# A change to a kernel

A Trainium2 kernel in Tile. Each change is traced through the code before it is run; then its result is given, and at the end why.

## The inputs

From the reference program:

~~~python
D_MODEL = 1024
BATCH = 1
SEQ = 256
DEPTH = 2
CTX_LEN = 256
GRID_W = 64
NORM_EPS = 1e-6
LRU_WIDTH = D_MODEL
LRU_BLOCKS = 16
LRU_BLOCK_W = LRU_WIDTH // LRU_BLOCKS
CONV_WIDTH = 4
RGLRU_C = 8.0
GLA_HEADS = 4
GLA_DK = D_MODEL // 2 // GLA_HEADS
GLA_DV = D_MODEL // GLA_HEADS
GLA_GATE_RANK = 16
GLA_TAU = 16.0
GLA_CHUNK = 64
ATT_HEADS = 8
ATT_KV_HEADS = 2
ATT_GROUP = ATT_HEADS // ATT_KV_HEADS
HEAD_DIM = 128
Q_BLOCK = 128
ROPE_THETA = 10000.0
ROPE_AXIS_DIM = HEAD_DIM // 2
D_FF = 4 * D_MODEL
N_BRANCHES = 3
BRANCH_WIDTH = D_MODEL
PROJ_WIDTHS = (LRU_WIDTH, LRU_WIDTH,
               GLA_HEADS * GLA_DK, GLA_HEADS * GLA_DK, GLA_HEADS * GLA_DV, GLA_HEADS * GLA_DV, 2 * GLA_GATE_RANK,
               ATT_HEADS * HEAD_DIM, ATT_KV_HEADS * HEAD_DIM, ATT_KV_HEADS * HEAD_DIM,
               N_BRANCHES * D_MODEL)
PROJ_SPLITS = tuple(sum(PROJ_WIDTHS[:i + 1]) for i in range(len(PROJ_WIDTHS) - 1))
D_PROJ = sum(PROJ_WIDTHS)
~~~

The reference program's inputs, by name, type and shape:

~~~text
x: float32 [1, 256, 1024]
c: float32 [1, 1024]
ctx: float32 [1, 256, 1024]
c_ctx: float32 [1024]
mod_w: float32 [2, 1024, 6144]
mod_b: float32 [2, 6144]
norm1_g: float32 [2, 1024]
norm2_g: float32 [2, 1024]
w_in: float32 [2, 1024, 9760]
conv_w: float32 [2, 4, 1024]
conv_b: float32 [2, 1024]
lru_a_w: float32 [2, 2, 16, 64, 64]
lru_a_b: float32 [2, 2, 1024]
lru_x_w: float32 [2, 2, 16, 64, 64]
lru_x_b: float32 [2, 2, 1024]
lru_lambda: float32 [2, 2, 1024]
gla_gate_w: float32 [2, 2, 16, 512]
gla_gate_b: float32 [2, 2, 512]
gla_norm_g: float32 [2, 256]
q_norm_g: float32 [2, 128]
k_norm_g: float32 [2, 128]
w_branch: float32 [2, 3, 1024, 1024]
w_out: float32 [2, 1024, 1024]
mlp_w1: float32 [2, 1024, 4096]
mlp_w2: float32 [2, 4096, 1024]
~~~

## The kernel

This version passes the check below. Parts that the changes do not touch are left out, as marked.

~~~python
from contextlib import ExitStack, nullcontext
import concourse.bass as bass
import concourse.tile as tile
from concourse import mybir
from concourse._compat import with_exitstack
F32 = mybir.dt.float32
F32R = mybir.dt.float32r
U32 = mybir.dt.uint32
AF = mybir.ActivationFunctionType
ALU = mybir.AluOpType
PSUM = bass.MemoryType.PSUM
D = 1024
KT = 8
T = 512
EPS = 1e-6
# ... lines 16 to 22 stand in the diff
E_KC, E_QC, E_O, E_NEW, E_DEC, E_K, E_V, E_KT, E_PT, E_XP = "V", "S", "S", "S", "G", "S", "S", "V", "V", "S"
# ... lines 24 to 32 stand in the diff
O_AQ, O_AK, O_AV, O_BG = 5152, 6176, 6432, 6688
PCOLS = {}
_n = 0
for _name, _w in (("n1", 8), ("n2", 8), ("modb", 48), ("cw", 32), ("cb", 8), ("ab", 16), ("xb", 16),
                  ("lam", 16), ("gb", 8), ("gng", 2), ("qg", 1), ("kg", 1)):
    PCOLS[_name] = (_n, _n + _w)
    _n += _w
NPAR = _n
def weight_order(l):
    o = []
    o += [("in", O_LY + 128 * i) for i in range(8)]
    o += [("in", O_LX + 128 * i) for i in range(8)]
    def head(h):
        return ([("in", O_GK + 128 * h), ("in", O_GQ + 128 * h)]
                + [("tok", O_GV + 256 * h, j) for j in range(2)]
                + [("in", O_GR + 256 * h), ("in", O_GR + 256 * h + 128)])
    def merge(b, i):
        return [("br", b, i), ("in", O_BG + 1024 * b + 128 * i)]
    for h in range(2):
        o += head(h)
    for i in range(4):
        o += merge(0, i)
# ... lines 55 to 77 left out
def trunk_kernel(ctx: ExitStack, tc: tile.TileContext, out: bass.AP, d: dict):
    nc = tc.nc
    V, S, G, P = nc.vector, nc.scalar, nc.gpsimd, nc.tensor
    const = ctx.enter_context(tc.tile_pool(name="const", bufs=1))
    wraw = ctx.enter_context(tc.tile_pool(name="wraw", bufs=WRB))
    wsp = ctx.enter_context(tc.tile_pool(name="wsp", bufs=WSPB))
    hp = ctx.enter_context(tc.tile_pool(name="hp", bufs=1))
    yp = ctx.enter_context(tc.tile_pool(name="yp", bufs=2))
    bigp = ctx.enter_context(tc.tile_pool(name="bigp", bufs=1))
    lp = ctx.enter_context(tc.tile_pool(name="lp", bufs=1))
    t2 = ctx.enter_context(tc.tile_pool(name="t2", bufs=NT2))
    t1 = ctx.enter_context(tc.tile_pool(name="t1", bufs=NT1))
    g2 = ctx.enter_context(tc.tile_pool(name="g2", bufs=G2B))
    sm = ctx.enter_context(tc.tile_pool(name="sm", bufs=2))
    ps_mm = ctx.enter_context(tc.tile_pool(name="ps_mm", bufs=PMM, space=PSUM))
    ps_mx = ctx.enter_context(tc.tile_pool(name="ps_mx", bufs=8 - PMM, space=PSUM))
    def tmp():
        return t2.tile([128, 512], F32, name="t2")
    def gtmp():
        return g2.tile([128, 512], F32, name="g2")
    def tmp1(dt=F32, shape=(128, 256)):
        return t1.tile(list(shape), dt, name="t1")
    def rsqrt(dst, src, scale, eps):
        n = src.shape[-1]
        V.tensor_scalar(dst, src, scale, eps, op0=ALU.mult, op1=ALU.add)
        G.tensor_tensor(dst, dst, mhalf[:, :n], op=ALU.pow)
    def cp(e):
        return {"V": V.tensor_copy, "S": S.copy, "G": G.tensor_copy}[e]
    def mx():
        return ps_mx.tile([128, 512], F32, name="mx")
    ident = const.tile([128, 128], F32, name="ident")
# ... lines 109 to 111 left out
    cs = const.tile([128, KT, 32], F32, name="cs")
    ones = const.tile([128, 128], F32, name="ones")
    meanc = const.tile([128, 1], F32, name="meanc")
    epsc = const.tile([128, 1], F32, name="epsc")
# ... lines 116 to 124 left out
    pick = const.tile([128, 2, 32], F32, name="pick")
# ... lines 126 to 128 left out
    def pc(l, name, a=0, n=None):
        lo, hi = PCOLS[name]
        return par[:, l, lo + a:hi if n is None else lo + a + n]
    th = const.tile([128, KT, 2], F32, name="th")
    S.activation(th, c8, AF.Tanh, scale=0.5)
    V.scalar_tensor_tensor(th, th, 1.0, c8, op0=ALU.add, op1=ALU.mult)
    V.tensor_scalar(cs[:, :, 0:2], th, 0.5, None, op0=ALU.mult)
    def load_x():
        x = bigp.tile([128, KT, T], F32, name="big")
        for k in range(0, KT, 2):
            nc.sync.dma_start(x[:, k:k + 2, :], d["xt"][:, k:k + 2, :])
        return x
    x1 = load_x()
    nc.sync.dma_start(par, d["par"])
    order = {(l,) + w: i for i, (l, w) in enumerate((l, w) for l in range(NL) for w in weight_order(l))}
    def weight(*key, hi=None, lo=None, ahead=AHEAD):
        with tc.high_priority(ahead):
            r = wraw.tile([128, 1024], F32, name="wraw")
            nc.sync.dma_start(r, d["wt"][order[key]])
            wh = wsp.tile([128, 1024], F32R, name="wh")
            wl = wsp.tile([128, 1024], F32R, name="wl")
            if hi == "V":
                V.tensor_copy(wh, r)
            else:
# ... lines 153 to 176 stand in the diff
        V.tensor_tensor(lo, src, hi.bitcast(F32), op=ALU.subtract)
    modT = [lp.tile([128, 48, 2], F32, name=f"modT{l}") for l in range(NL)]
    def mod_cols(l, n, terms, nk, dsts):
        ps = mx()
# ... lines 181 to 206 stand in the diff
                        S.activation(a, t, AF.Copy, scale=c)
                    elif b:
                        V.scalar_tensor_tensor(a, t, c, a, op0=ALU.mult, op1=ALU.add)
# ... lines 210 to 219 stand in the diff
        if u < 2:
            nc.sync.dma_start(t, src.rearrange("p k (h c) -> p k h c", h=2)[:, :, :, 256 * h:256 * h + 256])
        else:
            nc.sync.dma_start(t.rearrange("p k h c -> p k (h c)"), src[:, :, 512 * h:512 * h + 512])
# ... lines 224 to 230 stand in the diff
        acc = tmp()
        S.activation(acc[:, :n], x[:, 0, c0:c1], AF.Square)
        for k in range(1, KT):
            sq = tmp()
            S.activation(sq[:, :n], x[:, k, c0:c1], AF.Square)
            V.tensor_tensor(acc[:, :n], acc[:, :n], sq[:, :n], op=ALU.add)
        ps = mx()
        for t in range(nt):
            P.matmul(ps[:, t:t + 1], acc[:, 128 * t:128 * t + 128], meanc, start=True, stop=True)
        rs = sm.tile([128, 4], F32, name="rs")
        rsqrt(rs[:, :nt], ps[:, :nt], 1.0 / D, EPS)
        pb = mx()
        for t in range(nt):
            dg = tmp1()
            V.tensor_scalar(dg[:, :128], ident, rs[:, t:t + 1], None, op0=ALU.mult)
            P.matmul(pb[:, 128 * t:128 * t + 128], ones, dg[:, :128], start=True, stop=True)
        sb = tmp()
        S.copy(sb[:, :n], pb[:, :n])
        return pb, sb
    def norm_mul(l, which):
        a = sm.tile([128, 8, 2], F32, name="amul")
        g = pc(l, "n1" if which == 1 else "n2").unsqueeze(2).to_broadcast([128, 8, 2])
        return (hp.tile([128, KT, T], F32R, name="hh"), hp.tile([128, KT, T], F32R, name="hl"), a, g)
    def norm_apply(l, which, x, c0, c1, st, hn, ks):
        n = c1 - c0
        sh0, sc0 = (0, 8) if which == 1 else (24, 32)
        hh, hl, a, g = hn
# ... lines 258 to 278 left out
    st = norm_stats(x1, 0)
# ... lines 280 to 290 left out
    S.activation(la, la, AF.Exp, scale=-1.0)
    V.tensor_scalar(lb, la, 2.0, None, op0=ALU.add)
    V.reciprocal(lb, lb)
    V.tensor_tensor(la, la, lb, op=ALU.mult)
    V.tensor_tensor(lb, la, la, op=ALU.mult)
    V.tensor_scalar(lc, lb, 1.0 / 17, 1.0 / 15, op0=ALU.mult, op1=ALU.add)
    for n in (13, 11, 9, 7, 5, 3, 1):
        V.tensor_tensor(lc, lc, lb, op=ALU.mult)
        V.tensor_scalar(lc, lc, 1.0 / n, None, op0=ALU.add)
    V.tensor_tensor(lc, lc, la, op=ALU.mult)
    V.tensor_scalar(lam, lam, -1.0, 0.0, op0=ALU.mult, op1=ALU.max)
    V.scalar_tensor_tensor(lam, lc, 2.0, lam, op0=ALU.mult, op1=ALU.add)
# ... lines 303 to 305 left out
    lo_, _ = PCOLS["ab"]
    _, hi_ = PCOLS["xb"]
    V.tensor_scalar(habx, par[:, :, lo_:hi_], 0.5, None, op0=ALU.mult)
    for l in range(NL):
        last = l == NL - 1
        c0 = 256 if last else 0
        n0 = T - c0
        x = x1
        hh, hl = hn1[:2]
        if l == 0:
            nc.sync.dma_start(masks, d["masks"])
            nc.sync.dma_start(rmask, d["rmask"])
        def ytiles(tag):
            if last:
                y = yp.tile([128, KT, T], F32R, name="yp", tag=tag)
                return Tokens(y, 0), Tokens(y, 256)
            return (Tokens(yp.tile([128, KT, T], F32R, name="yh"), 0), Tokens(yp.tile([128, KT, T], F32R, name="yl"), 0))
        y1h, y1l = ytiles("yh")
        ge = {}
        ws_ = [yp.tile([128, 4, 2, T], F32, name="lru", tag=t) for t in ("yh", "yl")]
        ws_.append((yp if last else bigp).tile([128, 4, 2, T], F32, name="lru", tag="yl" if last else "big"))
        def gate_y(i):
            w = first[i] if l == 0 and i < 2 else weight(l, "in", O_LY + 128 * i, hi=E_LYH)
# ... lines 329 to 335 stand in the diff
            xp = t2.tile([128, 2, 260], F32, name="xp", tag="t2")
            G.memset(xp[:, :, 0:1], 0.0)
            G.memset(xp[:, :, 257:260], 0.0)
            cp(E_XP)(xp[:, :, 1:257], ps.rearrange("p (s t) -> p s t", s=2))
            xc3 = xc.rearrange("p (s t) -> p s t", s=2)
            V.tensor_scalar(xc3, xp[:, :, 0:256], pc(l, "cw", i, 1), pc(l, "cb", i, 1), op0=ALU.mult, op1=ALU.add)
# ... lines 342 to 347 stand in the diff
            nc.sync.dma_start(gw, d["lruw"][l, i])
            rt, tt, ix = (t[:, i % 4] for t in ws_)
# ... lines 350 to 358 stand in the diff
        def lru_decay(i):
            rt, tt, ix = (t[:, i % 4] for t in ws_)
            for dd in range(2):
                c2m = c2[:, l, 0, 8 * dd + i:8 * dd + i + 1]
                a2 = tmp()
                S.activation(rt[:, dd, :], rt[:, dd, :], AF.Exp, scale=c2m, bias=c2m)
                G.tensor_tensor(a2, rt[:, dd, :], rt[:, dd, :], op=ALU.mult)
                V.scalar_tensor_tensor(tt[:, dd, :], a2, 1.0, tt[:, dd, :], op0=ALU.add, op1=ALU.mult)
        def lru_scan(i):
            rt, tt, ix = (t[:, i % 4] for t in ws_)
            for dd in range(2):
                a, u, h = rt[:, dd, :], tt[:, dd, :], ix[:, dd, :]
                G.tensor_tensor(u, u, h, op=ALU.mult)
                if dd == 0:
                    V.tensor_tensor_scan(h, a, u, 0.0, op0=ALU.mult, op1=ALU.add)
                else:
                    V.tensor_tensor_scan(h[:, 255::-1], a[:, 255::-1], u[:, 255::-1], 0.0, op0=ALU.mult, op1=ALU.add)
                    V.tensor_tensor_scan(h[:, 511:255:-1], a[:, 511:255:-1], u[:, 511:255:-1], h[:, 0:1],
                                         op0=ALU.mult, op1=ALU.add)
            y = rt[:, 0, c0:]
            V.tensor_tensor(y, ix[:, 0, c0:], ix[:, 1, c0:], op=ALU.add)
            G.tensor_tensor(y, y, ge[i], op=ALU.mult)
            split_to(y1h[:, i, c0:], y1l[:, i, c0:], y)
        def gla_z():
            wz = tmp1(F32, (128, KT, 32))
            nc.sync.dma_start(wz, d["wz"][l])
            wzs = t2.tile([128, KT, 64], F32R, name="wzs", tag="t2")
            split_to(wzs[:, :, :32], wzs[:, :, 32:], wz)
            pz = mx()
            for k in range(KT):
                def hi():
                    P.matmul(pz[:64, :], wzs[:, k, :], hh[:, k, :], start=k == 0, stop=k == KT - 1)
                if k == 0:
                    hi()
                P.matmul(pz[:32, :], wzs[:, k, :32], hl[:, k, :], start=False, stop=False)
                if k:
                    hi()
            zt = tmp()
            zs = t2.tile([128, 512], F32R, name="zs", tag="t2")
            S.copy(zt[:32, :], pz[32:64, :])
            V.tensor_tensor(zt[:32, :], pz[:32, :], zt[:32, :], op=ALU.add)
            S.copy(zs[:32, :], zt[:32, :])
            S.copy(zs[64:96, :], zt[:32, :])
            V.tensor_tensor(zs[32:64, :], zt[:32, :], zs[:32, :].bitcast(F32), op=ALU.subtract)
            return zs
        def c64(t):
            return t.rearrange("p (c t) -> p c t", c=8)
        def gla_gates(h):
            gts = []
            eb = sm.tile([128, 2, 512], F32, name="eb", bufs=EBB)
            gwr = tmp1(F32, (128, 2, 128))
            nc.sync.dma_start(gwr[:96], d["glaw"][l, :, :, 128 * h:128 * h + 128])
            gws = tmp1(F32R, (128, 2, 128))
            S.copy(gws[:96], gwr[:96])
            V.tensor_tensor(gws[64:96], gwr[64:96], gws[64:96].bitcast(F32), op=ALU.subtract)
            for dd in range(2):
                pg = mx()
                P.matmul(pg, gws[:96, dd, :], zs[:96, :], start=True, stop=True)
                bz = pc(l, "gb", 4 * dd + h, 1)
                e, g = eb[:, dd, :], tmp()
                S.activation(e, pg, AF.Abs, bias=bz)
                V.tensor_scalar(g, pg, bz, 0.0, op0=ALU.add, op1=ALU.min)
                gts.append((e, g))
            S.activation(eb, eb, AF.Exp, scale=-1.0)
            S.activation(eb, eb, AF.Ln, bias=1.0)
            bs = []
            for dd, (e, g) in enumerate(gts):
                V.tensor_tensor(g, g, e, op=ALU.subtract)
                if dd == 0:
                    V.tensor_tensor_scan(e, rmask, g, 0.0, op0=ALU.mult, op1=ALU.add)
                else:
# ... lines 430 to 473 stand in the diff
            st = [[None] * 4 for _ in range(2)]
            pts, qhs = [], []
            for dd in range(2):
                b = c64(bs[dd])
                il, im = (63, 31) if dd == 0 else (0, 32)
                f0, f1 = (0, 1) if dd == 0 else (1, 0)
                bl = b[:, :, il:il + 1]
                bm = b[:, lo:, im:im + 1]
                e2, e1 = tmp(), tmp()
                V.tensor_tensor(c64(e2), bl.to_broadcast([128, 8, 64]), b, op=ALU.subtract)
                S.activation(e2, e2, AF.Exp, scale=1.0 / 16)
                S.activation(e1, bs[dd], AF.Exp, scale=1.0 / 16)
                e1p = e1.rearrange("p (t f c) -> p t f c", t=4, f=2)
                dec = sm.tile([128, 4, 2], F32, name="dec")
                cp(E_DEC)(dec, e1p[:, :, :, il])
                e2p = e2.rearrange("p (t f c) -> p t f c", t=4, f=2)
                kp = k_.rearrange("p (t f c) -> p t f c", t=4, f=2)
                qp = q_.rearrange("p (t f c) -> p t f c", t=4, f=2)
                kh = e2
                khp = kh.rearrange("p (t f c) -> p t f c", t=4, f=2)
                V.tensor_tensor(khp, kp, e2p, op=ALU.mult)
                kc = tmp1(F32, (128, 4, 64))
                cp(E_KC)(kc, khp[:, :, f0, :])
                V.tensor_tensor(khp[:, :, f0, :], kc, dec[:, :, f1].unsqueeze(2).to_broadcast([128, 4, 64]),
# ... lines 498 to 500 left out
                qh = e1
                qhp = qh.rearrange("p (t f c) -> p t f c", t=4, f=2)
                V.tensor_tensor(qhp[:, t0:], qp[:, t0:], e1p[:, t0:], op=ALU.mult)
                qc = tmp1(F32, (128, 4, 64))
                cp(E_QC)(qc[:, t0:], qhp[:, t0:, f1, :])
                V.tensor_tensor(qhp[:, t0:, f1, :], qc[:, t0:],
                                dec[:, t0:, f0].unsqueeze(2).to_broadcast([128, 4 - t0, 64]), op=ALU.mult)
                qhs.append(qh)
                em, en = tmp(), tmp()
                V.tensor_tensor(c64(em)[:, lo:], b[:, lo:], bm.to_broadcast([128, nq, 64]), op=ALU.subtract)
                S.activation(en[:, c0:], em[:, c0:], AF.Exp, scale=-1.0 / 16)
# ... lines 512 to 552 stand in the diff
            rs = sm.tile([128, 4], F32, name="grs")
            on = [tmp1() for _ in range(4 - t0)]
# ... lines 555 to 582 stand in the diff
            pg = gemm(weight(l, "in", O_BG + 1024 * b + 128 * i), hh, hl, c0)
            g = gtmp()
            S.activation(g[:, c0:], pg, AF.Tanh, scale=0.5)
            if b == 0:
                V.scalar_tensor_tensor(m[:, i, :], g[:, c0:], 1.0, pb, op0=ALU.add, op1=ALU.mult)
            else:
                V.scalar_tensor_tensor(g[:, c0:], g[:, c0:], 1.0, pb, op0=ALU.add, op1=ALU.mult)
# ... lines 590 to 600 stand in the diff
        nc.sync.dma_start(cst, d["ropec"])
        tab = [tmp().rearrange("p (a b c) -> p a b c", a=2, b=2) for _ in range(2)]
        for a in range(2):
            for b in range(2):
                V.tensor_tensor(tab[a][:, b], cst[:, b],
                                rt_[:, 2 * a + b:2 * a + b + 1, :].to_broadcast([128, 2, 128]), op=ALU.mult)
        def rope(dst, src, a, t):
            tw = tmp1()
            s3 = src.rearrange("p (h x) -> p h x", h=2)
            d3 = dst.rearrange("p (h x) -> p h x", h=2)
            s5 = src.rearrange("p (q f x) -> p q f x", q=4, f=2)
# ... lines 612 to 615 left out
            V.tensor_tensor(d3, s3, tab[a][:, 0, t].unsqueeze(1).to_broadcast([128, 2, 128]), op=ALU.mult)
            V.tensor_tensor(dst, dst, tw, op=ALU.add)
        ssk = sm.tile([128, 8], F32, name="ssk")
        ks = [tmp1() for _ in range(4)]
        ws = [weight(l, "tok", O_AK, j) for j in range(2)]
        for t in range(4):
            ps = gemm_tok(ws, hh, hl, t)
# ... lines 623 to 636 left out
        kT = []
        for j in range(2):
            pt = mx()
            for t in range(4):
                P.transpose(pt[:, 128 * t:128 * t + 128], ks[t][:, 128 * j:128 * j + 128], ident)
            k_ = tmp()
# ... lines 643 to 646 left out
        av = []
# ... lines 648 to 651 left out
        y3h, y3l = ytiles("yl")
        t0 = c0 // 128
        def gqa_q(j):
            qT = []
            ssq = sm.tile([128, 4, 4 - t0], F32, name="ssq")
            for g in range(2):
                ws = [weight(l, "tok", O_AQ + 512 * j + 256 * g, a) for a in range(2)]
                qs = {}
                for t in range(t0, 4):
                    ps = gemm_tok(ws, hh, hl, t)
                    q = tmp1()
                    for a in range(2):
                        S.activation(q[:, 128 * a:128 * a + 128], ps[:, 128 * a:128 * a + 128], AF.Square,
                                     accum_out=ssq[:, 2 * g + a, t - t0:t - t0 + 1])
                    if t < 2:
                        S.copy(q, ps)
                    else:
                        rope(q, ps, 0, t - 2)
                    qs[t] = q
                for a in range(2):
                    pt = mx()
                    for t in range(t0, 4):
                        P.transpose(pt[:, 128 * t:128 * t + 128], qs[t][:, 128 * a:128 * a + 128], ident)
                    q = tmp()
                    if not last:
                        S.activation(q[:, :256], pt[:, :256], AF.Copy, scale=pc(l, "qg"))
                    S.copy(q[:, 256:], pt[:, 256:])
                    qT.append(q)
# ... lines 680 to 694 stand in the diff
                    p = tmp()
                    S.activation(p[:, :128 * nk], psc[:, :128 * nk], AF.Exp, scale=r, bias=mxs[:, 1:2],
# ... lines 697 to 733 stand in the diff
            x = load_x()
        def residual(i, ps, s0, a, b):
            for s in range(a // 256, b // 256):
                c = slice(256 * s, 256 * s + 256)
                V.scalar_tensor_tensor(x[:, i, c], ps[:, 256 * s - a:256 * s - a + 256], s0[:, i, s:s + 1], x[:, i, c],
                                       op0=ALU.mult, op1=ALU.add)
        hn = None
        halves = ((256, 512),) if last else ((0, 256), (256, 512))
        if last:
            mq = [mod_load(l, 5, h, ("yh", "yl")[h]) for h in range(2)]
        for a, b in halves:
            for i in range(8):
                residual(i, gemm(weight(l, "out", i), mh, ml, a, b), ga, a, b)
            if hn is None:
                hn = norm_mul(l, 2)
            if last:
                mod_half(l, 5, 0, mq[0])
            with tc.high_priority(NHP):
# ... lines 752 to 757 stand in the diff
        hid = {}
        def up(c, i, a, b):
            uh, ul = hid[c]
            ps = gemm(weight(l, "w1", 8 * c + i), hh, hl, a, b)
            r, r2 = gtmp()[:, :b - a], gtmp()[:, :b - a]
            S.activation(r, ps, AF.Relu)
            V.scalar_tensor_tensor(r2, ps, 0.0, r, op0=ALU.max, op1=ALU.mult)
            split_to(uh[:, i, a:b], ul[:, i, a:b], r2)
        def down(c, i, a, b):
            residual(i, gemm(weight(l, "w2", c, i), *hid[c], a, b), modT[l][:, 40:48, :], a, b)
        for c in range(5):
            if c < 4:
                hid[c] = ytiles(("yh", "yl")[c % 2])
                n = NSPL if c == 0 and not last else 0
                for a, b in halves:
                    for i in range(n):
                        up(c, i, a, b)
# ... lines 775 to 801 stand in the diff
    import numpy as np
    f = np.float32
    A = {k: np.asarray(v) for k, v in inp.items()}
    a = {}
    def ktile(w, c, n):
        return w[:, c:c + n].reshape(8, 128, n).transpose(1, 0, 2)
    tiles = []
    for l in range(NL):
        for w in weight_order(l):
            if w[0] == "in":
                tiles.append(ktile(A["w_in"][l], w[1], 128))
            elif w[0] == "tok":
                tiles.append(ktile(A["w_in"][l], w[1], 256)[:, 4 * w[2]:4 * w[2] + 4])
            elif w[0] == "br":
                tiles.append(ktile(A["w_branch"][l, w[1]], 128 * w[2], 128))
            elif w[0] == "out":
                tiles.append(ktile(A["w_out"][l], 128 * w[1], 128))
            elif w[0] == "w1":
                tiles.append(ktile(A["mlp_w1"][l], 128 * w[1], 128))
            else:
                tiles.append(ktile(A["mlp_w2"][l][1024 * w[1]:1024 * w[1] + 1024], 128 * w[2], 128))
# ... lines 823 to 848 left out
    for dd in range(2):
# ... lines 850 to 855 left out
    for dd in range(2):
# ... lines 857 to 889 left out
~~~

## The check

Each version is built for the chip and then run in the instruction-level simulator with its race detector on. The run must end, and the outputs must be finite and agree with the reference within bounds. A version can fail by a data race, a semaphore race, a deadlock, NaN or inf, wrong values, a read of memory that it has not written, or a refusal by the build. The simulator fills memory that was never written with NaN and refuses most reads of bytes that still belong to an earlier tile. Tile gives a tile its slot at its first write; tiles of one tag take their slots in the order in which the code first writes them, while other ready work may be reordered; a deadlock over slots is found when the kernel is built. The race detector takes semaphore waits and drains, with what follows from them, as order. Queue order serves between TensorE's matmuls and transposes, except in the row-tile case below; on another engine it does not order a compute instruction's write after an earlier compute instruction's read, whatever the distance. It also counts as data races, when nothing orders them, two engines on one PSUM bank and 32-partition quadrant, reads included; two matmuls from different row tiles of one tiling mode into one bank and quadrant; and two Pool instructions in which different Q7 cores both read or both write the same 16 partitions, the cores being counted from each operand's start partition. A wait on an engine's compute instruction covers its earlier compute instructions. Most reads of SBUF or PSUM bytes last written under another tensor's name are refused, padding included.

## Change 1, to the kernel above

~~~diff
--- before.py
+++ after.py
@@ -16,7 +16,7 @@
 NT2, NT1 = 10, 14
 LYS0, LYS1 = (3, 2, 2, 1, 0), (3, 2, 2, 1, 0)
 MG = (0, 0, 4, 8, 8), (0, 0, 4, 8, 8)
-QORD = "q0q1mumsummsummmm", "q0q1mmmmmmmm"
+QORD = "q0mmfq1mmmfummm", "q0mmfq1mmmmmmf"
 WSPB, EBB, G2B, WRB = 3, 1, 3, 3
 NSPL = 5
 WQ = 1
@@ -24,9 +24,13 @@
 E_LYH, E_LXH, E_LXL = "S", "V", "V"
 PMM = 4
 NHP = 800
-MODM = (1,), (0, 3)
 GZP, G0P = 2, 6
 AHEAD = 800
+L_SM, L_PT = 4.0, 1.5
+L_CV, L_LG = 4.0, 1.0
+L_GE, L_GS, L_GT, L_GU, L_GP, L_GO, L_GN, L_GY = 7.0, 0.5, 0.8, 0.5, 1.5, 0.6, 1.5, 0.5
+LSEQ = "yyyxxxyyxzxyyxxygxkqvsrLkqvsrmmmmkqvsrmmmmkqvsr", "yyyxxxyyxzxyyxxygxkqvsrLkqvsrmmmmkqvsrmmmmkqvsr"
+M_A, M_K, M_S = 300, 1.5, 2.0
 NDVE = (0, 2, 5)
 NL = 2
 O_LX, O_LY, O_GQ, O_GK, O_GV, O_GR, O_GZ = 0, 1024, 2048, 2560, 3072, 4096, 5120
@@ -153,24 +157,61 @@
                 S.copy(wh, r)
             (G if lo == "G" else V).tensor_tensor(wl, r, wh.bitcast(F32), op=ALU.subtract)
         return wh, wl
+    clock = [0.0]
+    tasks = []
+    busy = [False]
+    def mm(o, a, b, **kw):
+        clock[0] += b.shape[-1] * (4 if b.dtype == F32 else 1) / 2400
+        P.matmul(o, a, b, **kw)
+    def tp(o, a):
+        clock[0] += a.shape[-1] * 2 / 2400
+        P.transpose(o, a, ident)
+    def step(t):
+        busy[0] = True
+        try:
+            t[0] = clock[0] + next(t[1])
+        except StopIteration:
+            tasks.remove(t)
+        busy[0] = False
+    def tick():
+        while not busy[0] and tasks:
+            t = min(tasks, key=lambda t: t[0])
+            if t[0] > clock[0]:
+                break
+            step(t)
+    def spawn(gen):
+        tasks.append([clock[0], gen])
+    def finish(done=lambda: not tasks):
+        while not done():
+            t = min(tasks, key=lambda t: t[0])
+            clock[0] = max(clock[0], t[0])
+            step(t)
+    done = set()
+    def need(l, *us):
+        finish(lambda: all((l, u) in done for u in us))
+    def chain(*gens):
+        for g in gens:
+            yield from g
     def gemm(w, xh, xl, c0, c1=T):
         wh, wl = (a.rearrange("p (k m) -> p k m", k=8) for a in w)
         n = c1 - c0
         ps = ps_mm.tile([128, 512], F32, name="mm")
         for k in range(KT):
             a, b = xh[:, k, c0:c1], xl[:, k, c0:c1]
-            P.matmul(ps[:, :n], wh[:, k, :], a, start=k == 0, stop=False)
-            P.matmul(ps[:, :n], wh[:, k, :], b, start=False, stop=False)
-            P.matmul(ps[:, :n], wl[:, k, :], a, start=False, stop=k == KT - 1)
+            tick()
+            mm(ps[:, :n], wh[:, k, :], a, start=k == 0, stop=False)
+            mm(ps[:, :n], wh[:, k, :], b, start=False, stop=False)
+            mm(ps[:, :n], wl[:, k, :], a, start=False, stop=k == KT - 1)
         return ps[:, :n]
     def gemm_tok(ws, hh, hl, tt):
         ps = ps_mm.tile([128, 512], F32, name="mm")
         c = slice(128 * tt, 128 * tt + 128)
         for k in range(KT):
             wh, wl = (a.rearrange("p (k m) -> p k m", k=4)[:, k % 4, :] for a in ws[k // 4])
-            P.matmul(ps[:, :256], hh[:, k, c], wh, start=k == 0, stop=False)
-            P.matmul(ps[:, :256], hh[:, k, c], wl, start=False, stop=False)
-            P.matmul(ps[:, :256], hl[:, k, c], wh, start=False, stop=k == KT - 1)
+            tick()
+            mm(ps[:, :256], hh[:, k, c], wh, start=k == 0, stop=False)
+            mm(ps[:, :256], hh[:, k, c], wl, start=False, stop=False)
+            mm(ps[:, :256], hl[:, k, c], wh, start=False, stop=k == KT - 1)
         return ps[:, :256]
     def split_to(hi, lo, src):
         S.copy(hi, src)
@@ -181,26 +222,32 @@
         for k in range(nk):
             w, r = terms(k)
             for j in range(4):
-                P.matmul(ps[32 * j:32 * j + 32, :n], w, r(n * j), start=k == 0, stop=k == nk - 1)
+                mm(ps[32 * j:32 * j + 32, :n], w, r(n * j), start=k == 0, stop=k == nk - 1)
         sb = tmp1()
         S.copy(sb[:, :n], ps[:, :n])
+        yield 0.8
         pt = mx()
         m = n // 128
         for i in range(m):
-            P.transpose(pt[:, 128 * i:128 * i + 128], sb[:, 128 * i:128 * i + 128], ident)
+            tp(pt[:, 128 * i:128 * i + 128], sb[:, 128 * i:128 * i + 128])
         src = pt[:, :n].rearrange("p (i j b) -> p j i b", i=m, j=4)[:, :, :, 0:2]
+        q = 4 // len(dsts)
         for h, o in enumerate(dsts):
-            dst = modT[l][:, o:o + 2 * m, :].rearrange("p (j i) b -> p j i b", j=2)
-            bia = pc(l, "modb", o, 2 * m).rearrange("p (j i) -> p j i", j=2).unsqueeze(3).to_broadcast([128, 2, m, 2])
-            V.tensor_tensor(dst, src[:, 2 * h:2 * h + 2], bia, op=ALU.add)
+            dst = modT[l][:, o:o + q * m, :].rearrange("p (j i) b -> p j i b", j=q)
+            bia = pc(l, "modb", o, q * m).rearrange("p (j i) -> p j i", j=q).unsqueeze(3).to_broadcast([128, q, m, 2])
+            V.tensor_tensor(dst, src[:, q * h:q * h + q], bia, op=ALU.add)
     def mod(l, u):
-        accs = []
         bs = (0, 1) if l == 0 or u < 2 else (1,)
         for j in range(2):
+            def load(k):
+                with tc.high_priority(M_A):
+                    t = tmp()
+                    nc.sync.dma_start(t, d["mod_w"][l, u][:, k, 512 * j:512 * j + 512])
+                return t
             acc = [tmp() for _ in bs]
+            nx = load(0)
             for k in range(KT):
-                t = tmp()
-                nc.sync.dma_start(t, d["mod_w"][l, u][:, k, 512 * j:512 * j + 512])
+                t, nx = nx, load(k + 1) if k + 1 < KT else None
                 for a, b in reversed(list(zip(acc, bs))):
                     c = cs[:, k, b:b + 1]
                     if k == 0:
@@ -210,10 +257,11 @@
                     else:
                         S.activation(t, t, AF.Copy, scale=c)
                         G.tensor_tensor(a, a, t, op=ALU.add)
-            accs.append(acc)
-        return lambda: mod_cols(
-            l, 256, lambda i: (pick[:, bs[i], :], lambda c: accs[c // 512][i][:, c % 512:c % 512 + 256]), len(bs),
-            (4 * u, 8 + 4 * u) if u < 2 else (8 * u, 8 * u + 4))
+                yield M_K
+            yield M_S
+            yield from mod_cols(l, 128, lambda i: (pick[:, bs[i], :], lambda c: acc[i][:, c:c + 128]), len(bs),
+                                (4 * u if j == 0 else 8 + 4 * u,) if u < 2 else (8 * u + 4 * j,))
+        done.add((l, u))
     def mod_load(l, u, h, tag):
         t = yp.tile([128, KT, 2, 256], F32, name="modw", tag=tag)
         src = d["mod_w"][l, u]
@@ -224,7 +272,9 @@
         return t
     def mod_half(l, u, h, t):
         dsts = (4 * u + 2 * h, 8 + 4 * u + 2 * h) if u < 2 else (8 * u + 4 * h, 8 * u + 4 * h + 2)
-        mod_cols(l, 128, lambda k: (cs[:, k, :], lambda c: t[:, k, c // 256, c % 256:c % 256 + 128]), KT, dsts)
+        for _ in mod_cols(l, 128, lambda k: (cs[:, k, :], lambda c: t[:, k, c // 256, c % 256:c % 256 + 128]), KT,
+                          dsts):
+            pass
     def norm_stats(x, c0, c1=T):
         n = c1 - c0
         nt = n // 128
@@ -329,7 +379,7 @@
             ps = gemm(w, hh, hl, c0)
             ge[i] = x[:, i, :256] if last else tmp()
             S.activation(ge[i], ps, AF.Gelu_apprx_tanh)
-        xcs = {}
+        xcs, at = {}, {}
         def lru_conv(i):
             ps = gemm(weight(l, "in", O_LX + 128 * i, hi=E_LXH, lo=E_LXL, ahead=AHEAD if l or i > 1 else 0), hh, hl, 0)
             xc = xcs[i] = tmp()
@@ -342,6 +392,7 @@
             for k in range(1, 4):
                 V.scalar_tensor_tensor(xc3, xp[:, :, k:k + 256], pc(l, "cw", 8 * k + i, 1), xc3,
                                        op0=ALU.mult, op1=ALU.add)
+            at[i] = clock[0] + L_CV
         def lru_gates(i):
             xc = xcs.pop(i)
             gw = sm.tile([128, 4, 128], F32, name="gw")
@@ -350,9 +401,10 @@
             for dd in range(2):
                 for q, dst in ((0, rt), (1, ix)):
                     pg = mx()
-                    P.matmul(pg, gw[:, 2 * dd + q, :], xc, start=True, stop=True)
+                    mm(pg, gw[:, 2 * dd + q, :], xc, start=True, stop=True)
                     S.activation(dst[:, dd, :], pg, AF.Tanh, scale=0.5,
                                  bias=habx[:, l, 16 * q + 8 * dd + i:16 * q + 8 * dd + i + 1])
+                    yield L_LG
                 c2p = c2[:, l, 1, 8 * dd + i:8 * dd + i + 1]
                 S.activation(tt[:, dd, :], rt[:, dd, :], AF.Tanh, scale=c2p, bias=c2p)
                 V.scalar_tensor_tensor(ix[:, dd, :], ix[:, dd, :], 1.0, xc, op0=ALU.add, op1=ALU.mult)
@@ -430,44 +482,46 @@
                     V.tensor_tensor_scan(e[:, ::-1], rmask, g[:, ::-1], 0.0, op0=ALU.mult, op1=ALU.add)
                 bs.append(e)
             return bs
-        LYS = LYS0, LYS1
-        ly = iter(range(8))
-        for j in range(LYS[l][0]):
-            gate_y(next(ly))
-        lru_conv(0)
-        for i in range(0, 8, 2):
-            lru_conv(i + 1)
-            lru_gates(i)
-            if i < 6:
-                lru_conv(i + 2)
-            lru_gates(i + 1)
-            for j in range(2):
-                lru_decay(i + j)
-            tt = ws_[1][:, i % 4:i % 4 + 2]
-            S.activation(tt, tt, AF.Sqrt, scale=0.25, bias=epsc)
-            for j in range(LYS[l][i // 2 + 1]):
-                gate_y(next(ly))
-            for j in range(2):
-                lru_scan(i + j)
-            if i == GZP:
-                zs = gla_z()
-            if i == G0P:
-                gates0 = gla_gates(0)
+        def lru():
+            for i in range(0, 8, 2):
+                for j in (i, i + 1):
+                    while at.get(j, 1e9) > clock[0]:
+                        yield 0.3
+                    yield from lru_gates(j)
+                for j in (i, i + 1):
+                    lru_decay(j)
+                tt = ws_[1][:, i % 4:i % 4 + 2]
+                S.activation(tt, tt, AF.Sqrt, scale=0.25, bias=epsc)
+                for j in (i, i + 1):
+                    while j not in ge:
+                        yield 0.3
+                    lru_scan(j)
+            done.add((l, "lru"))
         hg = sm.tile([128, 2], F32, name="hg")
         V.tensor_scalar(hg, pc(l, "gng"), 0.5, None, op0=ALU.mult)
-        y2h, y2l = ytiles("yl")
+        kq, vs, yr, bss, spare = {}, {}, {}, {}, []
+        def htmp(i):
+            return spare[0][:, i, :] if spare else tmp()
+        def gla_kq(h, i):
+            ps = gemm(weight(l, "in", (O_GK, O_GQ)[i] + 128 * h), hh, hl, (0, c0)[i])
+            t = kq[h, i] = htmp((2 * h + i) % 4)
+            if i:
+                S.activation(t[:, c0:], ps, AF.Copy, scale=128.0 ** -0.5)
+            else:
+                cp(E_K)(t, ps)
+        def gla_v(h):
+            wv = [weight(l, "tok", O_GV + 256 * h, j) for j in range(2)]
+            vs[h] = [tmp1() for _ in range(4)]
+            for t in range(4):
+                cp(E_V)(vs[h][t], gemm_tok(wv, hh, hl, t))
+        def gla_r(h, j):
+            pr = gemm(weight(l, "in", O_GR + 256 * h + 128 * j), hh, hl, c0)
+            y = yr[h, j] = htmp(4 + (2 * h + j) % 4)
+            S.activation(y[:, c0:], pr, AF.Tanh, scale=0.5)
+            V.scalar_tensor_tensor(y[:, c0:], y[:, c0:], 1.0, pr, op0=ALU.add, op1=ALU.mult)
         def gla(h):
-            bs = gla_gates(h) if h else gates0
-            pk = gemm(weight(l, "in", O_GK + 128 * h), hh, hl, 0)
-            k_ = tmp()
-            cp(E_K)(k_, pk)
-            pq = gemm(weight(l, "in", O_GQ + 128 * h), hh, hl, c0)
-            q_ = tmp()
-            S.activation(q_[:, c0:], pq, AF.Copy, scale=128.0 ** -0.5)
-            wv = [weight(l, "tok", O_GV + 256 * h, j) for j in range(2)]
-            v_ = [tmp1() for _ in range(4)]
-            for t in range(4):
-                cp(E_V)(v_[t], gemm_tok(wv, hh, hl, t))
+            bs = gla_gates(h) if h else bss[0]
+            k_, q_, v_ = kq[h, 0], kq[h, 1], vs[h]
             lo = c0 // 64
             nq = 8 - lo
             t0 = c0 // 128
@@ -512,41 +566,46 @@
                 S.activation(em[:, c0:], em[:, c0:], AF.Exp, scale=1.0 / 16)
                 V.tensor_tensor(em[:, c0:], em[:, c0:], q_[:, c0:], op=ALU.mult)
                 V.tensor_tensor(en[:, c0:], en[:, c0:], k_[:, c0:], op=ALU.mult)
+                yield L_GE
                 psc = mx()
                 for t in range(t0, 4):
                     c = slice(128 * t, 128 * t + 128)
-                    P.matmul(psc[:, c], en[:, c], em[:, c], start=True, stop=True)
+                    mm(psc[:, c], en[:, c], em[:, c], start=True, stop=True)
                 for t in range(t0, 4):
-                    P.matmul(psc[64 * f0:64 * f0 + 64, 128 * t + 64 * f1:128 * t + 64 * f1 + 64],
+                    mm(psc[64 * f0:64 * f0 + 64, 128 * t + 64 * f1:128 * t + 64 * f1 + 64],
                              kc[:, t, :], qc[:, t, :], start=True, stop=True)
                 pt = tmp().rearrange("p (t c) -> p t c", t=4)
                 G.memset(pt[:, t0:], 0.0)
                 V.copy_predicated(pt[:, t0:, :], masks[:, dd:dd + 1, :].to_broadcast([128, 4 - t0, 128]).bitcast(U32),
                                   psc.rearrange("p (t c) -> p t c", t=4)[:, t0:, :])
                 pts.append(pt)
+                yield L_GS
                 seq = (0, 1, 2, 3) if dd == 0 else (1, 0, 3, 2)
                 pkt = mx()
                 for t in seq[:3]:
-                    P.transpose(pkt[:, 128 * t:128 * t + 128], kh[:, 128 * t:128 * t + 128], ident)
+                    tp(pkt[:, 128 * t:128 * t + 128], kh[:, 128 * t:128 * t + 128])
                 kt = tmp()
                 if dd == 0:
                     cp(E_KT)(kt[:, :384], pkt[:, :384])
                 else:
                     S.copy(kt[:, :256], pkt[:, :256])
                     S.copy(kt[:, 384:], pkt[:, 384:])
+                yield L_GT
                 cur = None
                 for j, t in enumerate(seq):
                     st[dd][t] = cur
                     if j == 3:
                         break
                     pu = mx()
-                    P.matmul(pu[:, :256], kt[:, 128 * t:128 * t + 128], v_[t], start=True, stop=True)
+                    mm(pu[:, :256], kt[:, 128 * t:128 * t + 128], v_[t], start=True, stop=True)
                     new = tmp1()
                     if cur is None:
                         cp(E_NEW)(new, pu[:, :256])
                     else:
                         V.scalar_tensor_tensor(new, cur, decp[:, t:t + 1], pu[:, :256], op0=ALU.mult, op1=ALU.add)
                     cur = new
+                    yield L_GU
+            yield L_GP
             pt = tmp().rearrange("p (t c) -> p t c", t=4)
             V.tensor_tensor(pt[:, t0:], pts[0][:, t0:], pts[1][:, t0:], op=ALU.add)
             ss = sm.tile([128, 4], F32, name="gss")
@@ -555,28 +614,31 @@
             for t in range(t0, 4):
                 c = slice(128 * t, 128 * t + 128)
                 po = mx()
-                mm = [(pt[:, t, :], v_[t])]
-                mm += [(qhs[dd][:, c], st[dd][t]) for dd in range(2) if st[dd][t] is not None]
-                for j, (a, b) in enumerate(mm):
-                    P.matmul(po[:, :256], a, b, start=j == 0, stop=j == len(mm) - 1)
+                terms = [(pt[:, t, :], v_[t])]
+                terms += [(qhs[dd][:, c], st[dd][t]) for dd in range(2) if st[dd][t] is not None]
+                for j, (a, b) in enumerate(terms):
+                    mm(po[:, :256], a, b, start=j == 0, stop=j == len(terms) - 1)
                 o = on[t - t0]
                 S.activation(o, po[:, :256], AF.Square, accum_out=ss[:, t:t + 1])
                 cp(E_O)(o, po[:, :256])
+                yield L_GO
             rsqrt(rs[:, t0:], ss[:, t0:], 1.0 / 256, EPS)
             for t in range(t0, 4):
                 o = on[t - t0]
                 V.tensor_scalar(o, o, rs[:, t:t + 1], None, op0=ALU.mult)
+            while (h, 1) not in yr:
+                yield 0.3
+            yield L_GN
             for j in range(2):
-                pr = gemm(weight(l, "in", O_GR + 256 * h + 128 * j), hh, hl, c0)
-                y = tmp()
-                S.activation(y[:, c0:], pr, AF.Tanh, scale=0.5)
-                V.scalar_tensor_tensor(y[:, c0:], y[:, c0:], 1.0, pr, op0=ALU.add, op1=ALU.mult)
+                y = yr.pop((h, j))
                 po = mx()
                 for t in range(t0, 4):
-                    P.transpose(po[:, 128 * t:128 * t + 128], on[t - t0][:, 128 * j:128 * j + 128], ident)
+                    tp(po[:, 128 * t:128 * t + 128], on[t - t0][:, 128 * j:128 * j + 128])
                 V.scalar_tensor_tensor(y[:, c0:], po[:, c0:], hg[:, j:j + 1], y[:, c0:],
                                        op0=ALU.mult, op1=ALU.mult)
                 split_to(y2h[:, 2 * h + j, c0:], y2l[:, 2 * h + j, c0:], y[:, c0:])
+                yield L_GY
+            done.add((l, "gla", h))
         m = None
         def merge(b, i, yh, yl):
             pb = gemm(weight(l, "br", b, i), yh, yl, c0)
@@ -590,11 +652,40 @@
                 V.tensor_tensor(m[:, i, :], m[:, i, :], g[:, c0:], op=ALU.add)
             if b == 2:
                 split_to(mh[:, i, c0:], ml[:, i, c0:], m[:, i, :])
-        m = x[:, :, :256] if last else bigp.tile([128, KT, T], F32, name="big")
-        for h in range(4):
-            gla(h)
-            for i in range(MG[l][h], MG[l][h + 1]):
-                merge(0, i, y1h, y1l)
+        mi = iter(range(8))
+        h = 0
+        ly, lx = iter(range(8)), iter(range(8))
+        spawn(lru())
+        for c in LSEQ[l]:
+            if c == "y":
+                gate_y(next(ly))
+            elif c == "x":
+                lru_conv(next(lx))
+            elif c == "z":
+                zs = gla_z()
+            elif c == "g":
+                bss[0] = gla_gates(0)
+            elif c in "kq":
+                gla_kq(h, "kq".index(c))
+            elif c == "v":
+                gla_v(h)
+            elif c == "s":
+                if h:
+                    finish(lambda: (l, "gla", h - 1) in done)
+                spawn(gla(h))
+            elif c == "r":
+                for j in range(2):
+                    gla_r(h, j)
+                h += 1
+            elif c == "L":
+                finish(lambda: (l, "lru") in done)
+                y2h, y2l = ytiles("yl")
+                if last:
+                    spare.append(yp.tile([128, 8, T], F32, name="spare", tag="yh"))
+                m = x[:, :, :256] if last else bigp.tile([128, KT, T], F32, name="big")
+            elif c == "m":
+                merge(0, next(mi), y1h, y1l)
+        finish()
         rt_ = tmp().rearrange("p (a b) -> p a b", a=4)
         nc.sync.dma_start(rt_, d["ropeg"][l])
         cst = tmp().rearrange("p (a b c) -> p a b c", a=2, b=2)
@@ -680,15 +771,14 @@
             rs = sm.tile([128, 4, 4 - t0], F32, name="rsq")
             rsqrt(rs.rearrange("p a b -> p (a b)"), ssq.rearrange("p a b -> p (a b)"), 1.0, 128.0 * EPS)
             return qT, rs
-        def attend(j, qT, rs):
-            for g in range(4):
+        def attend(j, gs, qT, rs):
+            for g in gs:
                 po = mx()
                 for t in range(t0, 4):
                     nk = 4 if t >= 2 else 2
                     r = rs[:, g, t - t0:t - t0 + 1]
                     psc = mx()
-                    P.matmul(psc[:, :128 * nk], qT[g][:, 128 * t:128 * t + 128], kT[j][:, :128 * nk],
-                             start=True, stop=True)
+                    mm(psc[:, :128 * nk], qT[g][:, 128 * t:128 * t + 128], kT[j][:, :128 * nk], start=True, stop=True)
                     mxs = sm.tile([128, 4], F32, name="mxs", bufs=4)
                     V.tensor_reduce(mxs[:, 0:1], psc[:, :128 * nk], axis=mybir.AxisListType.X, op=ALU.max)
                     V.tensor_scalar(mxs[:, 1:2], mxs[:, 0:1], r, -1.0, op0=ALU.mult, op1=ALU.mult)
@@ -697,37 +787,37 @@
                                  accum_out=mxs[:, 2:3])
                     V.reciprocal(mxs[:, 3:4], mxs[:, 2:3])
                     V.tensor_scalar(p[:, :128 * nk], p[:, :128 * nk], mxs[:, 3:4], None, op0=ALU.mult)
+                    yield L_SM
                     pt = mx()
                     for i in range(nk):
-                        P.transpose(pt[:, 128 * i:128 * i + 128], p[:, 128 * i:128 * i + 128], ident)
+                        tp(pt[:, 128 * i:128 * i + 128], p[:, 128 * i:128 * i + 128])
                     pT = tmp()
                     cp(E_PT)(pT[:, :128 * nk], pt[:, :128 * nk])
+                    yield L_PT
                     for i in range(nk):
-                        P.matmul(po[:, 128 * t:128 * t + 128], av[i][:, 128 * j:128 * j + 128],
-                                 pT[:, 128 * i:128 * i + 128], start=i == 0, stop=i == nk - 1)
+                        mm(po[:, 128 * t:128 * t + 128], av[i][:, 128 * j:128 * j + 128],
+                           pT[:, 128 * i:128 * i + 128], start=i == 0, stop=i == nk - 1)
                 split_to(y3h[:, 4 * j + g, c0:], y3l[:, 4 * j + g, c0:], po[:, c0:])
-        units = iter(range(2, 6) if l == 0 else ())
-        sums = []
         mi = iter(range(8))
         qs = {}
         for st_ in QORD[l]:
             if st_ == "q":
                 qs[len(qs)] = gqa_q(len(qs))
             elif st_ in "01":
-                attend(int(st_), *qs[int(st_)])
+                for g in ((0, 1), (2, 3)):
+                    spawn(attend(int(st_), g, *qs[int(st_)]))
+            elif st_ == "f":
+                finish()
             elif st_ == "m":
                 merge(1, next(mi), y2h, y2l)
             elif st_ == "u" and l == 0:
-                sums.append(mod(0, next(units)))
-            elif st_ == "s" and l == 0:
-                sums.pop(0)()
+                spawn(chain(*(mod(0, u) for u in range(2, 6))))
+        if l:
+            finish()
         mh, ml = ytiles("yh")
         for i in range(8):
             merge(2, i, y3h, y3l)
-            if l == 0 and i in MODM[0]:
-                sums.append(mod(0, next(units)))
-            if l == 0 and i in MODM[1]:
-                sums.pop(0)()
+        need(l, 2)
         ga = sm.tile([128, 8, 2], F32, name="ga1")
         V.tensor_scalar(ga, modT[l][:, 16:24, :], 0.5, None, op0=ALU.mult)
         if l == 0:
@@ -752,6 +842,8 @@
                 st = norm_stats(x, a, b)
             if last:
                 mod_half(l, 5, 1, mq[1])
+                done.add((l, 5))
+            need(l, 3, 4)
             with tc.high_priority(NHP):
                 norm_apply(l, 2, x, a, b, st, hn, range(8))
         hh, hl = hn[:2]
@@ -775,27 +867,22 @@
                 for i in range(n, 8):
                     up(c, i, c0, T)
             if c == 0:
-                sums += [mod(0, u) for u in units]
+                need(l, 5)
             if c == 4 and not last:
+                need(1, 0, 1)
                 hn1 = norm_mul(l + 1, 1)
                 for a, b in halves[::-1]:
                     for i in range(8):
                         down(3, i, a, b)
                     with tc.high_priority(NHP):
                         norm_apply(l + 1, 1, x, a, b, norm_stats(x, a, b), hn1, range(8))
-                for f in sums:
-                    f()
             elif c > 0:
                 for i in range(8):
                     down(c - 1, i, c0, T)
-                    if i in (3, 7) and sums:
-                        sums.pop(0)()
                     if c == 4:
                         nc.sync.dma_start(out[:, i, :], x[:, i, 256:])
-            if l == 0 and 1 <= c < 4:
-                sums.append(mod(1, 2 * c - 2))
-                if c < 3:
-                    sums.append(mod(1, 2 * c - 1))
+            if l == 0 and c == 0:
+                spawn(chain(*(mod(1, u) for u in range(5))))
         x1 = x
 _DIN = ("wt", "mod_w", "xt", "cs", "par", "lruw", "glaw", "wz", "ropeg", "ropec", "ident", "masks", "rmask")
 def layout(inp):
~~~

### Trace

**Step 1. The hunks in order.**
- Constants: QORD is rewritten, MODM goes, delays and LSEQ arrive. `NT2, NT1 = 10, 14` stays.
- Tasks: `clock`, `tick`, `spawn` and `finish` interleave generators. The `gemm` loops call `tick()`.
- `mod_cols`/`mod`: 512-column halves, one load ahead (tag t2), PSUM tag mx.
- `mod_half` drains its generator.
- LRU: `at` times, yields in `lru_gates`.
- GLA: projections are hoisted into `gla_kq`, `gla_v`, `gla_r` (t2, t1, or the new `spare` on tag yh). `gla` becomes a generator.
- LSEQ driver: `L` creates y2, `spare` and `m`.
- Attention: two generators per `j`.
- Tail: `need` and `done` replace `sums`.

**Step 2. `mod_cols` shapes.** `mod` now passes n = 128, so m = 1, one destination, q = 4. Quadrant j takes columns `128*j`, and `dst` is 4 columns from `4 * u` or `8 + 4 * u` (or `8 * u + 4 * j`). Two halves cover the same 8 columns per unit as before, and every `modT` column is still written.

**Step 3. Units before use.** Does each `need` have a spawner? QORD[0] holds one `u`, which spawns mod(0, 2..5). Layer 0, c == 0 spawns mod(1, 0..4). Layer 1's unit 5 ends with `done.add((l, 5))`. No `need` waits on an unspawned unit.

**Step 4. Names across yields.** `gla(0)` is spawned before `L` assigns `y2h`. It first waits on `while (h, 1) not in yr`, then for its timed phases. The LRU needs about 10 units after the last `x`, while k, q and v take over 18 (layer 1: 5.12 + 2.56 + 10.2), so it should be done before `s`. `L` then follows `r` at once, before `gla(0)` reaches `y2h`.

**Step 5. Attention slots.** `f` precedes `q1` in both strings. During attend(0), t2 holds tab[0], two kT and four qT, which is 7. Two `p` tiles make 9, and each `p` is freed by transposes that need no new t2 tile. For mx, two `po` tiles leave two slots for `psc` and `pt`, `psc` freed by the Exp activation into `p` and `pt` by a copy. This holds within 10 and 4.

**Step 6. t1 in GLA.** The next head's v (4), this head's v (4) and states (6) make 14. Can `on` still get slots? `po` for t = 0 frees v[0] and a state before the first `on` write. `kc` and `qc` go after the second group of `psc` matmuls, before the second `new`. It fits.

**Step 7. t2 in GLA, layer 0.** With spawn at C, each `gla_r` gemm is 24 x 512/2400 = 5.12. The first task step runs at C and yields `L_GE` = 7.0.
- y0 is written after C + 5.12.
- The task wakes at about C + 7.04. Because `t[0] = clock[0] + next(t[1])` reads the clock before the step's matmuls, it steps again at about 8.32, 9.28, 10.35 and 11.41.
- The dd = 1 part is emitted at about 12.48, in the last tick of the second gemm.
- y1 is written at about 13.12.

So when dd = 1 writes `en`, t2 holds zs, k, q, y0, qh0, pt0, e2, e1, em and en: exactly 10. y1 then takes the slot freed when `en` is multiplied by k. Layer 0 fits without a spare slot.

**Step 8. t2 in GLA, layer 1, head 0.** Here c0 = 256. LSEQ[1] is "...kqvsrL...", and `spare.append` runs only at `L`, so `htmp` returns `tmp()` for head 0's k, q, y0 and y1. Each `gla_r` gemm is 24 x 256/2400 = 2.56, so y0 is written after about C + 2.56 and y1 after C + 5.12. Both come before the wake at C + 7 and well before dd = 1. A leftover LRU task would have to add several microseconds of matmuls inside 16 ticks to change that, and step 4 has it finished.

At dd = 1, `em, en = tmp(), tmp()`, the live t2 tiles are:
1. zs, read by `gla_gates` of heads 1 to 3, which come later.
2. k_, still to be read by `en[:, c0:] ... k_`.
3. q_, still to be read by `em[:, c0:] ... q_`.
4. y0, read at the end of `gla(0)`.
5. y1, likewise.
6. qh of dd = 0, kept in `qhs` for `po`.
7. pt of dd = 0, kept in `pts` for the sum.
8. e2 (kh).
9. e1 (qh of dd = 1).
10. em.

`en` is the eleventh, and the pool has `NT2` = 10.

**Step 9. Can any of the ten be freed before `en` is written?**
- e2's last readers are the `tp(pkt...)` transposes. `pkt` and `psc` share tag mx, whose tiles are first written in code order, and `psc` comes first. `psc` is `mm(psc[:, c], en[:, c], em[:, c])`, which needs `en`. So e2 stays.
- em's own exponent must follow en's read of em; q_ waits on that, and k_ on en.
- qh0, e1, pt0 and the y tiles wait on a later t2 tile (the summed `pt`) and on later mx tiles.
- zs waits on gates whose `g` tiles are later in tag t2.

Reordering other ready work frees none of them. dd = 0's e2, em, en and kt are already freeable, and layer 1's `ge` lies in x, so neither adds to nor relieves the count. The old order took y after the dd loop, giving zs, k, q, qh0, pt0, e2, e1, em, en = 9.

**Step 10. Later layer-1 heads.** From head 1 on, k, q and y lie in `spare`, which takes ws_[0]'s yh slot after the LRU. Their t2 load is lower, so the overload belongs to head 0.

**Step 11. Weighing.** Steps 2 to 7 close. Steps 8 and 9 give a cycle: `en` waits for a t2 slot, and every holder waits on `en` or on something behind it. It follows from tag order, not from engine timing. The forecast is a slot deadlock found when the kernel is built. The remaining doubt is in the left-out lines.

Verdict before the run: it deadlocks (chance of passing: 8 in 100).

### Result

The version deadlocked.

~~~text
DeadlockException: Deadlock detected!
Tile t2_11854 (needed by I-11856, InstActivation from kernel.py::565) is waiting for a slot of tag 't2' (without tag= or offset=, a tile's tag is its name) of pool 't2' (bufs=10); all of that tag's slots are held by t2_11485, t2_11566, t2_11696, t2_11743, t2_11777, t2_11803, t2_11836, t2_11837, t2_11853, zs_11023.
Tile mm_12240 (needed by I-12245, InstMatmult from kernel.py::165) is waiting for a slot of tag 'mm' (without tag= or offset=, a tile's tag is its name) of pool 'ps_mm' (bufs=4); all of that tag's slots are held by mm_11938, mm_11987, mm_12039, mm_12195.
Tile wh_12371 (needed by I-12373, InstTensorCopy from kernel.py::157) is waiting for a slot of tag 'wh' (without tag= or offset=, a tile's tag is its name) of pool 'wsp' (bufs=3); all of that tag's slots are held by wh_12236, wh_12306, wh_12337.
Tile wraw_12526 (needed by I-12527, InstDMACopy from kernel.py::151) is waiting for a slot of tag 'wraw' (without tag= or offset=, a tile's tag is its name) of pool 'wraw' (bufs=3); all of that tag's slots are held by wraw_12369, wraw_12427, wraw_12483.
If the tiles on a line above must be live at the same time, raise bufs= for their tag or give some of them another tag.
  line 972, in kernel: with tile.TileContext(nc) as tc:
~~~

## Trying a fix

Steps 8 and 9 found this: kernel.py::565 is the `en` exponent, t2_11854 is `en`, t2_11853 is `em`, and zs_11023 is one of the ten holders in t2 (bufs=10). `LSEQ[1]` must create `spare` before head 0's `r`, removing y0 and y1 from t2.

~~~diff
--- before.py
+++ after.py
@@ -30,5 +30,5 @@
 L_CV, L_LG = 4.0, 1.0
 L_GE, L_GS, L_GT, L_GU, L_GP, L_GO, L_GN, L_GY = 7.0, 0.5, 0.8, 0.5, 1.5, 0.6, 1.5, 0.5
-LSEQ = "yyyxxxyyxzxyyxxygxkqvsrLkqvsrmmmmkqvsrmmmmkqvsr", "yyyxxxyyxzxyyxxygxkqvsrLkqvsrmmmmkqvsrmmmmkqvsr"
+LSEQ = "yyyxxxyyxzxyyxxygxkqvsrLkqvsrmmmmkqvsrmmmmkqvsr", "yyyxxxyyxzxyyxxygxkqvsLrkqvsrmmmmkqvsrmmmmkqvsr"
 M_A, M_K, M_S = 300, 1.5, 2.0
 NDVE = (0, 2, 5)
~~~

With `L` before `r`, `htmp` puts y0 and y1 in `spare`, so `en` is the ninth live t2 tile of ten. `L` issues no projection matmul, and the LRU should already be done, so the clock barely moves. `spare` waits for the yh slot of `ws_[0]`, whose last readers come earlier and need nothing from `r`. `y2h` is still assigned before use. The main risk is a second fault in layer 1's later heads or tail that the deadlock hid. Chance of passing: 77 in 100.

The patched version passed the check.

The run confirms that creating `spare` before head 0's `r` in `LSEQ[1]` removes the deadlock; the patched version was not run on a chip. It cures the fault. The cause's "must create" is too strong, since the message itself offers `raise bufs=`. It gives something up: head 0's y0 and y1 now wait for the yh slot of `ws_[0]`, so their writes come after the LRU's last readers of it. Layer 0's string keeps the old order and passes.

## Why change 1 failed

The rule comes from the check above: a tile takes its slot at its first write, and tiles of one tag are first written in code order. A slot therefore cannot be had by letting a later tile of the tag go first. Before the change, `gla` made `y` after the dd loop, when the `em` and `en` tiles of both passes had already been used, so the loop's peak stayed below `NT2`.

On a chip. The build stops while the instructions are being ordered, so no program exists and nothing reaches a chip.

The trace in hindsight. Steps 8 and 9 decided it, and step 9's nine for the older order recounts correctly.

Step 4 is false in a number: "take over 18" should be 5.12 + 2.56 + 10.24 = 17.92 for layer 1, before any task matmuls. It also has an order wrong: `gla(0)` goes through its timed phases first and reaches `while (h, 1) not in yr` after them, with only `yield L_GN` between that wait and the use of `y2h`. The use still comes after `L`, because in `LSEQ` the letter `L` follows `r` at once. Step 6's "states (6) make 14" overstates layer 1, where only t = 2 and 3 are read, so four states are kept.

The message does not name the layer or head. The patched version alters only layer 1's order around head 0's `r` and passes, which places the deadlock there. Step 7's finding that layer 0 fits in ten is borne out, since `LSEQ[0]` and `NT2` = 10 are unchanged in the patched version.

To carry over. When a change hoists tiles ahead of a loop or turns the loop into an interleaved task, recount the live tiles of each tag at the loop's peak for every layer, including a fallback allocation used before its replacement buffer exists. Then check that at least one holder's release does not wait, directly or through other work, on the tile that lacks a slot.
